# A change to a kernel

A Trainium2 kernel in Tile for eight cores. Each change is traced through the code before it is run; then its result is given, and at the end why.

## The reference

~~~python
import math
import jax, jax.numpy as jnp
from jax import lax
import numpy as np
D_MODEL = 1024
BATCH = 1
SEQ = 2048
DEPTH = 2
HEAD_DIM = 64
N_HEADS_SB = 4
N_HEADS_DIL = 12
W_SB = N_HEADS_SB * HEAD_DIM
W_DIL = N_HEADS_DIL * HEAD_DIM
MIX_WIDTH = W_SB + W_DIL
IN_COLS = 4 * W_SB + 4 * W_DIL
DIL_PATTERNS = ((128, 1), (512, 4), (2048, 16))
ROPE_THETA = 500000.0
ROPE_DIM = HEAD_DIM // 4
BLOCK = 128
EPS = 1e-6
kernel_name = "hybrid_stickbreak_dilated_gated"
def _rmsnorm(x, g):
    xf = x.astype(jnp.float32)
    y = xf * lax.rsqrt(jnp.mean(xf * xf, axis=-1, keepdims=True) + EPS)
    return (y * g.astype(jnp.float32)).astype(x.dtype)
def _partial_rope(x, pos):
    half = ROPE_DIM // 2
    inv_freq = 1.0 / (ROPE_THETA ** (jnp.arange(half, dtype=jnp.float32) * 2.0 / ROPE_DIM))
    ang = pos.astype(jnp.float32)[:, None] * inv_freq[None, :]
    cos = jnp.cos(ang)[None, :, None, :]
    sin = jnp.sin(ang)[None, :, None, :]
    xf = x.astype(jnp.float32)
    x1 = xf[..., :half]
    x2 = xf[..., half:ROPE_DIM]
    rot = jnp.concatenate([x1 * cos - x2 * sin, x2 * cos + x1 * sin], axis=-1)
    return jnp.concatenate([rot, xf[..., ROPE_DIM:]], axis=-1).astype(x.dtype)
def _stick_breaking(q, k, v):
    B, S, H, Dh = q.shape
    nblk = S // BLOCK
    scale = 1.0 / math.sqrt(Dh)
    qt = q.transpose(0, 2, 1, 3)
    kt = k.transpose(0, 2, 1, 3)
    vt = v.transpose(0, 2, 1, 3)
    idx = jnp.arange(BLOCK)
    tri_in = (idx[:, None] > idx[None, :]).astype(jnp.float32)
    blk_idx = jnp.arange(nblk)
    tri_blk = (blk_idx[:, None] > blk_idx[None, :]).astype(jnp.float32)
    outs = []
    for i in range(nblk):
        nk = i + 1
        lk = nk * BLOCK
        qblk = qt[:, :, i * BLOCK:(i + 1) * BLOCK]
        z = jnp.einsum('bhqd,bhkd->bhqk', qblk, kt[:, :, :lk],
                       preferred_element_type=jnp.float32) * scale
        qpos = i * BLOCK + idx
        mask = jnp.arange(lk)[None, :] < qpos[:, None]
        ls_z = jax.nn.log_sigmoid(z)
        log_surv = jnp.where(mask, ls_z - z, 0.0)
        lsb = log_surv.reshape(B, H, BLOCK, nk, BLOCK)
        within = jnp.einsum('bhqnj,js->bhqns', lsb, tri_in,
                            precision=lax.Precision.HIGHEST)
        totals = jnp.sum(lsb, axis=-1)
        later = jnp.einsum('bhqm,mn->bhqn', totals, tri_blk[:nk, :nk],
                           precision=lax.Precision.HIGHEST)
        acc = (within + later[..., None]).reshape(B, H, BLOCK, lk)
        a = jnp.where(mask, jnp.exp(ls_z + acc), 0.0)
        o = jnp.einsum('bhqk,bhkd->bhqd', a, vt[:, :, :lk],
                       preferred_element_type=jnp.float32)
        outs.append(o.astype(q.dtype))
    o = jnp.concatenate(outs, axis=2)
    return o.transpose(0, 2, 1, 3)
def _dilated_window(q, k, v, window, dilation):
    B, S, H, Dh = q.shape
    r = dilation
    span = window // r
    L = S // r
    nb = -(-L // BLOCK)
    Lp = nb * BLOCK
    scale = 1.0 / math.sqrt(Dh)
    def to_blocks(t):
        t = t.reshape(B, L, r, H, Dh).transpose(0, 2, 1, 3, 4)
        t = jnp.pad(t, ((0, 0), (0, 0), (0, Lp - L), (0, 0), (0, 0)))
        return t.reshape(B, r, nb, BLOCK, H, Dh)
    def with_prev(t):
        prev = jnp.concatenate([jnp.zeros_like(t[:, :, :1]), t[:, :, :-1]], axis=2)
        return jnp.concatenate([prev, t], axis=3)
    qb = to_blocks(q)
    kk = with_prev(to_blocks(k))
    vv = with_prev(to_blocks(v))
    i = jnp.arange(BLOCK)[:, None]
    j = jnp.arange(2 * BLOCK)[None, :]
    n = jnp.arange(nb)[:, None, None]
    dist = BLOCK + i - j
    mask = (dist >= 0) & (dist <= span) & ((n > 0) | (j >= BLOCK))
    mask = mask[None, None, :, None]
    s = jnp.einsum('brnqhd,brnkhd->brnhqk', qb, kk,
                   preferred_element_type=jnp.float32) * scale
    s = jnp.where(mask, s, -jnp.inf)
    m = jnp.max(s, axis=-1, keepdims=True)
    p = jnp.exp(s - m)
    l = jnp.sum(p, axis=-1, keepdims=True)
    o = jnp.einsum('brnhqk,brnkhd->brnqhd', p, vv,
                   preferred_element_type=jnp.float32)
    o = o / jnp.transpose(l, (0, 1, 2, 4, 3, 5))
    log_den = (m + jnp.log(l))[..., 0].transpose(0, 1, 2, 4, 3)
    o = o.reshape(B, r, Lp, H, Dh)[:, :, :L].transpose(0, 2, 1, 3, 4).reshape(B, S, H, Dh)
    log_den = log_den.reshape(B, r, Lp, H)[:, :, :L].transpose(0, 2, 1, 3).reshape(B, S, H)
    return o, log_den
def _dilated_mixture(q, k, v):
    outs, dens = [], []
    for window, dilation in DIL_PATTERNS:
        o, ld = _dilated_window(q, k, v, window, dilation)
        outs.append(o)
        dens.append(ld)
    outs = jnp.stack(outs, axis=0)
    alpha = jax.nn.softmax(jnp.stack(dens, axis=0), axis=0)
    return jnp.sum(alpha[..., None] * outs, axis=0).astype(q.dtype)
def setup_float32(seed: int = 0) -> dict:
    key = jax.random.key(0)
    ks = jax.random.split(key, 6)
    x = jax.random.normal(ks[0], (BATCH, SEQ, D_MODEL), jnp.float32)
    norm_g = 1.0 + 0.02 * jax.random.normal(ks[1], (DEPTH, D_MODEL), jnp.float32)
    w_in = jax.random.normal(ks[2], (DEPTH, D_MODEL, IN_COLS), jnp.float32) * D_MODEL ** -0.5
    q_norm_g = 1.0 + 0.02 * jax.random.normal(ks[3], (DEPTH, HEAD_DIM), jnp.float32)
    k_norm_g = 1.0 + 0.02 * jax.random.normal(ks[4], (DEPTH, HEAD_DIM), jnp.float32)
    w_out = jax.random.normal(ks[5], (DEPTH, MIX_WIDTH, D_MODEL), jnp.float32) * (
        MIX_WIDTH ** -0.5 * (2 * DEPTH) ** -0.5)
    return {"x": x, "norm_g": norm_g, "w_in": w_in, "q_norm_g": q_norm_g,
            "k_norm_g": k_norm_g, "w_out": w_out}
def reference_float32(x, norm_g, w_in, q_norm_g, k_norm_g, w_out):
    B, S, _ = x.shape
    pos = jnp.arange(S)
    cuts = np.cumsum([W_SB] * 4 + [W_DIL] * 3).tolist()
    for layer in range(DEPTH):
        h = _rmsnorm(x, norm_g[layer])
        proj = jnp.einsum('bsd,dc->bsc', h, w_in[layer])
        qa, ka, va, ga, qd, kd, vd, gd = jnp.split(proj, cuts, axis=-1)
        heads = lambda t, n: t.reshape(B, S, n, HEAD_DIM)
        oa = _stick_breaking(heads(qa, N_HEADS_SB), heads(ka, N_HEADS_SB), heads(va, N_HEADS_SB))
        oa = oa.reshape(B, S, W_SB) * jax.nn.silu(ga)
        qd = _partial_rope(_rmsnorm(heads(qd, N_HEADS_DIL), q_norm_g[layer]), pos)
        kd = _partial_rope(_rmsnorm(heads(kd, N_HEADS_DIL), k_norm_g[layer]), pos)
        od = _dilated_mixture(qd, kd, heads(vd, N_HEADS_DIL))
        od = od.reshape(B, S, W_DIL) * jax.nn.silu(gd)
        y = jnp.einsum('bsc,cd->bsd', jnp.concatenate([oa, od], axis=-1), w_out[layer])
        x = x + y.astype(x.dtype)
    return x
_drawn_inputs = setup_float32
def setup_float32(seed=0):
    import zlib
    import numpy as np
    out = dict(_drawn_inputs(seed))
    spreads = {}
    factors = {'norm_g': 8.0, 'q_norm_g': 8.0, 'k_norm_g': 8.0}
    for name, (base, spread) in spreads.items():
        noise = np.random.default_rng([zlib.crc32(name.encode()), seed]).standard_normal(out[name].shape)
        drawn = base * np.exp(spread * noise) if base else spread * noise
        out[name] = __import__('jax').numpy.asarray(drawn.astype(out[name].dtype))
    for name, factor in factors.items():
        out[name] = (out[name] * factor).astype(out[name].dtype)
    return out
def setup_inputs():
    return {k: jnp.asarray(v).astype(jnp.bfloat16) for k, v in setup_float32(0).items()}
def reference(**inputs):
    out = reference_float32(**{k: v.astype(jnp.float32) for k, v in inputs.items()})
    return jax.tree.map(lambda v: v.astype(jnp.bfloat16), out)
~~~

## The kernel

This version passes the check below. Parts that the changes do not touch are left out, as marked.

~~~python
import numpy as np
import ml_dtypes
import concourse.bass as bass
from concourse import mybir
from concourse.kernels.custom_comms.mesh import tile_mesh_allgather_device, tile_mesh_alltoall_device
ALL = ("core_a", "core_b", "hbm")
GROUPS = [list(range(8))]
NEG = -1.0e30
EPS = 1e-6
ZMAX = 40.0
def input_shard_spec():
    return {"x": (None, ALL, None)}
def _constants():
    f32 = np.float32
    bf = ml_dtypes.bfloat16
    i = np.arange(128)
    add = lambda ok: np.where(ok, 0.0, NEG)
    def band(q, k):
        d = q[:, None] - k[None, :]
        return (d >= 0) & (d <= 128)
    mask = add(band(128 + i, np.arange(256))).astype(f32)
    t2 = add(band(np.arange(256), i)).T
    t1 = t2[:, :128]
    maskt = np.concatenate([t2, t2, t1, t1, t1, t1], 1).astype(bf)
    mb, mbt, msb = [], [], []
    for par in range(2):
        q = 512 + 2 * i + par
        ks = [384 + i, 512 + i, 640 + i]
        mb.append(add(band(q, np.concatenate(ks))))
        mbt.append(np.concatenate([add(band(q, ks[1])).T, add(band(q, ks[2])).T, add(band(q + 256, ks[2])).T], 1))
        strict = lambda kk: add(q[:, None] > kk[None, :]).T
        msb.append(np.concatenate([strict(ks[1]), strict(ks[2])], 1))
    mb = np.stack(mb).astype(f32)
    mbt = np.stack(mbt).astype(bf)
    msb = np.stack(msb).astype(bf)
    inv = (1.0 / (np.float32(500000.0) ** (np.arange(8, dtype=f32) * np.float32(2.0) / np.float32(16)))).astype(f32)
    ang = np.arange(2048, dtype=f32)[:, None] * inv[None, :]
    C = np.ones((64, 2048), f32)
    S = np.zeros((64, 2048), f32)
# ... lines 40 to 56 left out
    def regroup(n):
        p = np.zeros((128, 128), f32)
        p[i, (i % n) * (128 // n) + i // n] = 1.0
        return p
# ... lines 61 to 66 left out
def kernel(tc, ins, outs):
    nc = tc.nc
    dt = mybir.dt
    f32, fr, f16, b16 = dt.float32, dt.float32r, dt.float16, dt.bfloat16
    AF = mybir.ActivationFunctionType
    OP = mybir.AluOpType
    V, SC, G, PE, SY = nc.vector, nc.scalar, nc.gpsimd, nc.tensor, nc.sync
# ... lines 74 to 82 left out
    with st:
        cp = st.enter_context(tc.sbuf_pool(name="cp", bufs=1))
# ... lines 85 to 87 left out
        po = st.enter_context(tc.psum_pool(name="po", bufs=2))
        dr = st.enter_context(tc.tile_pool(name="dr", bufs=2, space=bass.MemoryType.DRAM))
        def ps_mm(name="mm"):
            return pm.tile([128, 512], f32, name="mm")
        turn = [0]
        def ps_p():
            turn[0] += 1
            return ps_mm() if turn[0] % 2 else po.tile([128, 512], f32, name="o")
        def ps_z():
            return pz.tile([128, 512], f32, name="sz")
        xt = cp.tile([128, 2, 1024], f32, name="xt")
        KA = cp.tile([128, 2048], fr, name="KA")
        KB = cp.tile([128, 2048], fr, name="KB")
        QA = cp.tile([128, 2048], fr, name="QA")
        QB = cp.tile([128, 1024], fr, name="QB")
        KBo = cp.tile([128, 1024], fr, name="KBo")
        KS = cp.tile([128, 2048], fr, name="KS")
        QS = cp.tile([128, 1024], fr, name="QS")
        vrecv = cp.tile([128, 8, 2, 192], f16, name="vrecv")
        grecv = cp.tile([128, 8, 256], f16, name="grecv")
        wp = st.enter_context(tc.sbuf_pool(name="wp", bufs=4))
        rope = cp.tile([128, 2, 256], f32, name="rope")
        mats = cp.tile([128, 640], fr, name="mats")
        mask = cp.tile([128, 256], f32, name="mask")
        maskt = cp.tile([128, 1024], b16, name="maskt")
        mb = cp.tile([128, 384], f32, name="mb")
        mbt = cp.tile([128, 384], b16, name="mbt")
        msb = cp.tile([128, 256], b16, name="msb")
        eyeb = cp.tile([128, 128], b16, name="eyeb")
        eyeh = cp.tile([128, 128], f16, name="eyeh")
        perms = cp.tile([128, 512], f32, name="perms")
        delta = cp.tile([128, 16], f32, name="delta")
        eps = cp.tile([128, 1], f32, name="eps")
        zero = cp.tile([128, 512], f16, name="zero")
        gcol = cp.tile([128, 4], f32, name="gcol")
        gq = cp.tile([128, 4], b16, name="gq")
        gb = cp.tile([128, 2, 1024], b16, name="gb")
        last = {}
        def warm(n, operand):
            p = ps_z()
            for _ in range(n):
                last["pe"] = PE.matmul(p[:], lhsT=operand[:, 0:128], rhs=operand[:, 0:512], start=True, stop=True).ins
        perm, bones, tri, ones, eyer = [mats[:, 128 * k:128 * k + 128] for k in range(5)]
        V.memset(eps[:], EPS)
        CHUNKS = [1792, 3328, 2048, 3584, 2304, 256, 1024, 3840, 1280, 768, 1536, 0, 512, 2560, 2816, 3072]
        W = {}
        def wslice(l, j):
            return w_in[l].rearrange("(k p) c -> p k c", p=128)[:, :, CHUNKS[j]:CHUNKS[j] + 256]
        def prefetch_w(l, j):
            W[l, j] = wp.tile([128, 8, 256], fr, name="wb")
            G.dma_start(out=W[l, j][:], in_=wslice(l, j))
        def load_w(l, j, stage):
            if j >= 16:
                return
            W[l, j] = t = wp.tile([128, 8, 256], fr, name="wb")
# ... lines 143 to 147 left out
        def norm_rows(l, i, src, gb, hT, np_):
            junk = np_.tile([128, 512], fr, name="sq", bufs=1)[:].bitcast(f16)
            h = np_.tile([128, 1024], fr, name="h", bufs=2)
            ss = np_.tile([128, 2], f32, name="ss", bufs=2)
# ... lines 152 to 159 left out
            for half in range(2):
# ... lines 161 to 164 left out
                (SC.copy if half else V.tensor_copy)(hT[:, half * 4:half * 4 + 4, i:256:2],
                                                     p[:].rearrange("p (k f) -> p k f", k=4))
        def v1(t, b, nb=1):
            return t[:, b * 128:(b + nb) * 128]
        def v2(t, res, n, nb=1):
            return t[:, n * 512 + res:(n + nb) * 512:4]
        def v2o(t, e, n, nb=1):
            return t[:, n * 256 + e:(n + nb) * 256:2]
        def v3(t, p):
            return t[:, p::t.shape[1] // 128]
        vslot = v1
        for l in range(2):
            with tc.sbuf_pool(name=f"p1_{l}", bufs=1) as p1, contextlib.ExitStack() as st_l:
                hT = p1.tile([128, 8, 256], fr, name="hT")
                def stage():
                    return p1.tile([128, 8, 256], b16, name="stg", bufs=4)
# ... lines 181 to 218 left out
                def k8(t):
                    return t[0:64].rearrange("p (r f) -> p r f", r=8)
# ... lines 221 to 223 left out
                def a2a(n, src):
                    inc = cc.remote_dma_broadcast_einops(dsts[n], src, remote_sem=cc.sems[n], rearrange="R p S f -> S p R f")
                    cc.wait_inc(cc.sems[n], inc, acquire=[dsts[n]])
                def sbuf_k():
                    return p1.tile([64, 8, 256], fr, name="sk", bufs=3)
# ... lines 229 to 242 left out
                def bc(t):
                    return t.unsqueeze(1).to_broadcast([128, 2, 256])
                def two(t):
                    return t[:].rearrange("p (b f) -> p b f", b=2)
                def qk_norm(p, gc):
                    sq = p1.tile([128, 512], fr, name="sq", bufs=1)
                    qg = p1.tile([128, 512], fr, name="qg", bufs=1)
                    SC.activation(sq[:], p[:], AF.Square)
                    SC.activation(qg[:], p[:], AF.Identity, scale=gc)
                    t1 = p1.tile([128, 512], f32, name="t1", bufs=2)
                    t2 = p1.tile([128, 512], f32, name="t2")
# ... lines 254 to 257 left out
                    rr = p1.tile([128, 512], f32, name="rr", bufs=2)
# ... lines 259 to 264 left out
                def heads(j):
                    return [(4 * (j % 3) + 2 * b + o // 64, o, b) for b in range(2) for o in (0, 64)]
                def parity(t):
                    return t.rearrange("p (c i) -> p i c", i=2)
                gQ, gK = gcol[:, 2 * l:2 * l + 1], gcol[:, 2 * l + 1:2 * l + 2]
                sKA, sKB = sbuf_k(), sbuf_k()
                sG = p1.tile([128, 8, 256], f16, name="sG")
# ... lines 272 to 294 left out
                def g_chunk(j, c):
                    p = proj(j)
                    eg = p1.tile([128, 512], f32, name="t1", bufs=2)
# ... lines 298 to 329 left out
                sQB = p1.tile([64, 8, 128], fr, name="sq2", bufs=2)
# ... lines 331 to 342 left out
                sQS = p1.tile([64, 8, 128], fr, name="sq2", bufs=2)
# ... lines 344 to 349 left out
                sV = p1.tile([128, 8, 2, 192], f16, name="sV")
# ... lines 351 to 366 left out
            with tc.sbuf_pool(name=f"p2_{l}", bufs=1) as p2:
                va = p2.tile([128, 3, 16, 128], f16, name="va")
                vb1 = p2.tile([128, 16, 128], f16, name="vb1")
                vb23 = p2.tile([128, 2, 8, 128], f16, name="vb23")
                vs = p2.tile([128, 16, 128], f16, name="vs")
                wo = p2.tile([128, 8, 1024], b16, name="wo")
                osend = p2.tile([128, 8, 256], f16, name="osend")
                recv = p2.tile([128, 8, 256], f16, name="recv")
# ... lines 375 to 378 left out
                vd = dr.tile([2048, 128], f16, name="vd")
# ... lines 380 to 393 left out
                mA = p2.tile([128, 48], f32, name="mA")
                mB = p2.tile([128, 48], f32, name="mB")
                G.memset(mB[:], 0.0)
                def rowmax(p, off, width, mk, dst):
                    junk = p2.tile([128, 384], b16, name="jk", bufs=2)
                    V.tensor_tensor_reduce(out=junk[:, 0:width], in0=p[:, off:off + width], in1=mk, scale=1.0, scalar=-3.0e38,
                                           op0=OP.add, op1=OP.max, accum_out=dst)
                def combine(m, Q, g):
                    p = ps_mm()
                    pj = perms[:, 0:128] if g == 16 else perms[:, 384:512]
                    PE.matmul(p[0:16, 0:128], lhsT=m[:, 0:16], rhs=pj, start=True, stop=True)
                    PE.matmul(p[0:16, 128:256], lhsT=m[:, 16:32], rhs=perms[:, 128:256], start=True, stop=True)
                    PE.matmul(p[0:16, 256:384], lhsT=m[:, 32:48], rhs=perms[:, 256:384], start=True, stop=True)
                    mt = p2.tile([16, 384], f32, name="mt", bufs=2)
                    V.tensor_copy(mt[:], p[0:16, 0:384])
                    d = dr.tile([16, 384], f32, name="md")
                    SY.dma_start(out=d[:], in_=mt[:])
                    Y = p2.tile([128, 3, 128], f32, name="Y", bufs=2)
                    hi = slice(64, 64 + g)
                    SY.dma_start(out=Y[hi, 0].rearrange("p (b j) -> p b j", b=g), in_=d[0:g, 0:128].rearrange("b (q j) -> q b j", q=g))
                    e = g // 4
                    for a in range(4):
                        SY.dma_start(out=Y[64 + a * e:64 + a * e + e, 1].rearrange("p (n j) -> p n j", n=4),
                                     in_=d[0:4 * e, 128 + 32 * a:160 + 32 * a].rearrange("(e n) j -> e n j", n=4))
                    last["sync"] = SY.dma_start(out=Y[hi, 2], in_=d[0:g, 256:384]).ins
                    V.tensor_tensor(out=Y[hi, 0], in0=Y[hi, 0], in1=Y[hi, 1], op=OP.max)
                    V.tensor_tensor(out=Y[hi, 0], in0=Y[hi, 0], in1=Y[hi, 2], op=OP.max)
                    V.tensor_tensor(out=Q[hi].rearrange("p (j q) -> p j q", q=g),
                                    in0=Y[hi, 0].unsqueeze(2).to_broadcast([g, 128, g]),
                                    in1=delta[hi, 0:g].unsqueeze(1).to_broadcast([g, 128, g]), op=OP.mult)
                def pass1():
                  for p3 in range(0, 16, 4):
                    yield
# ... lines 427 to 487 left out
                def stick():
                    for half in range(2):
                        os_ = pos.tile([128, 512], f32, name="os")
                        A = None
                        mlast = 8 * half + 7
                        for m in range(mlast, -1, -1):
                            yield
                            t0 = max(m // 2, 4 * half)
                            c0 = (t0 - 4 * half) * 128
                            L = 512 - c0
                            qs = slice(t0 * 128, 4 * half * 128 + 512)
                            diag = m // 2 >= 4 * half
                            p = ps_z()
                            PE.matmul(p[:, c0:512], lhsT=v1(KS, m), rhs=QS[:, qs], start=True, stop=not diag, skip_group_check=True)
                            if diag:
                                PE.matmul(p[:, c0:c0 + 128], lhsT=eyeb[:], rhs=msb[:, (m % 2) * 128:(m % 2) * 128 + 128], start=False, stop=True, skip_group_check=True)
                            zc = p2.tile([128, 512], fr, name="zc", bufs=2)
                            V.tensor_scalar(out=zc[:, c0:512], in0=p[:, c0:512], scalar1=ZMAX, scalar2=None, op0=OP.min)
                            e = p2.tile([128, 512], f32, name="e", bufs=2)
                            SC.activation(e[:, c0:512], zc[:, c0:512].bitcast(f32), AF.Exp)
                            sp = p2.tile([128, 512], fr, name="sp", bufs=2)
                            SC.activation(sp[:, c0:512], e[:, c0:512], AF.Ln, bias=1.0)
                            pw = ps_z()
                            PE.matmul(pw[:, c0:512], lhsT=eyer, rhs=zc[:, c0:512], start=True, stop=False, skip_group_check=True)
                            PE.matmul(pw[:, c0:512], lhsT=tri, rhs=sp[:, c0:512], start=False, stop=A is None, skip_group_check=True)
                            if A is not None:
                                ca = A[1]
                                PE.matmul(pw[:, ca:512], lhsT=ones, rhs=A[0][:, ca:512], start=False, stop=True, skip_group_check=True)
                            P = p2.tile([128, 512], f16, name="Ps", bufs=2)
                            SC.activation(P[:, c0:512], pw[:, c0:512], AF.Exp)
                            PE.matmul(os_[:, c0:512], lhsT=vs[:, m, :], rhs=P[:, c0:512], start=(m == mlast), stop=(m == 0), skip_group_check=True)
                            if m > 0:
                                An = p2.tile([128, 512], fr, name="A", bufs=2)
                                if A is None:
                                    G.memset(An[:].bitcast(f32), 0.0)
                                    G.tensor_copy(An[:, c0:512], sp[:, c0:512].bitcast(f32))
                                else:
                                    if A[1] > c0:
                                        G.tensor_copy(An[:, c0:A[1]], sp[:, c0:A[1]].bitcast(f32))
                                    last["pool"] = G.tensor_tensor(out=An[:, A[1]:512], in0=A[0][:, A[1]:512].bitcast(f32), in1=sp[:, A[1]:512].bitcast(f32), op=OP.add).ins
                                A = (An, c0)
                        s = slice(1024 + half * 512, 1024 + half * 512 + 512)
                        V.tensor_tensor(out=osend[64:128, 4 * half:4 * half + 4, 128:256], in0=os_[64:128].rearrange("p (t f) -> p t f", t=4),
                                        in1=grecv[64:128, 4 * half:4 * half + 4, 128:256], op=OP.mult)
                def interleave(a, b, ratio):
                    due = 0.0
                    for _ in a:
                        due += ratio
                        while due >= 1.0:
                            next(b, None)
                            due -= 1.0
                sb_gen = stick()
                interleave(pass1(), sb_gen, 0.35)
                combine(mB, QB, 8)
                for _ in range(3):
                    next(sb_gen, None)
                with tc.issue_after(last["sync"]):
                    for q in range(8):
# ... lines 546 to 553 left out
                def o_bank():
                    o = po.tile([128, 512], f32, name="o")
                    PE.matmul(o[:], lhsT=zero[:, 0:128], rhs=zero[:], start=True, stop=False, skip_group_check=True)
                    return o
                def acc(o, lhsT, rhs):
                    last["pv"] = PE.matmul(o, lhsT=lhsT, rhs=rhs, start=False, stop=False, skip_group_check=True).ins
                def finish(o, orow, lrow, gs, emit):
                    den = p2.tile([128, 512], f32, name="den", bufs=2)
                    rows = slice(orow, orow + 64)
                    SC.activation(den[rows], o[lrow:lrow + 64], AF.Ln)
                    SC.activation(den[rows], den[rows], AF.Exp, scale=-1.0)
                    V.tensor_tensor(out=den[rows].rearrange("p (t f) -> p t f", f=gs.shape[2]), in0=den[rows].rearrange("p (t f) -> p t f", f=gs.shape[2]), in1=gs, op=OP.mult)
                    emit(den[rows])
                def pass2():
                    PA3 = p2.tile([128, 16, 128], f16, name="PA3")
                    for p3 in range(0, 16, 4):
                        yield
                        p = ps_mm()
                        PE.matmul(p[:], lhsT=eyeb[:], rhs=maskt[:, 512:1024], start=True, stop=False, skip_group_check=True)
                        for k in range(4):
                            acc(p[:, k * 128:k * 128 + 128], v3(KA, p3 + k), v3(QA, p3 + k))
                        SC.activation(PA3[:, p3:p3 + 4], p[:].rearrange("p (b f) -> p b f", b=4), AF.Exp)
                    oa = o_bank()
                    for n in range(4):
                        oa_next = o_bank() if n < 3 else None
                        banks = {n: oa, n + 1: oa_next}
                        for q in range(16):
                            acc(oa[:, q::16], va[:, 2, q, :], PA3[:, q, n * 32:n * 32 + 32])
                        def o1(b):
                            return banks[b // 4][:, (b % 4) * 128:(b % 4) * 128 + 128]
                        for b in range(4 * n, 4 * n + 4, 2):
                            yield
                            p = ps_mm()
                            w = 384 if b == 14 else 512
                            PE.matmul(p[:, 0:w], lhsT=eyeb[:], rhs=maskt[:, 0:w], start=True, stop=False, skip_group_check=True)
                            for k in range(2):
                                acc(p[:, k * 256:k * 256 + 128], v1(KA, b + k), v1(QA, b + k))
                                if b + k < 15:
                                    acc(p[:, k * 256 + 128:k * 256 + 256], v1(KA, b + k), v1(QA, b + k + 1))
                            P = p2.tile([128, 512], f16, name="P", bufs=4)
                            SC.activation(P[:, 0:w], p[:, 0:w], AF.Exp)
                            for k in range(2):
# ... lines 596 to 599 left out
                        def o2(res, m):
                            return banks[m][:, res::4]
                        if n < 3:
                            for rp in range(0, 4, 2):
                                yield
                                p = ps_mm()
                                PE.matmul(p[:], lhsT=eyeb[:], rhs=maskt[:, 0:512], start=True, stop=False, skip_group_check=True)
                                for k in range(2):
                                    acc(p[:, k * 256:k * 256 + 256], v2(KA, rp + k, n), v2(QA, rp + k, n, 2))
                                P = p2.tile([128, 512], f16, name="P", bufs=4)
                                SC.activation(P[:], p[:], AF.Exp)
                                for k in range(2):
                                    for d in range(2):
                                        acc(o2(rp + k, n + d), va[:, 1, (rp + k) * 4 + n, :],
                                            P[:, k * 256 + d * 128:k * 256 + d * 128 + 128])
                        else:
                            yield
                            p = ps_mm()
                            PE.matmul(p[:], lhsT=eyeb[:], rhs=maskt[:, 512:1024], start=True, stop=False, skip_group_check=True)
                            for k in range(4):
                                acc(p[:, k * 128:k * 128 + 128], v2(KA, k, 3), v2(QA, k, 3))
                            P = p2.tile([128, 512], f16, name="P", bufs=4)
                            SC.activation(P[:], p[:], AF.Exp)
                            for k in range(4):
                                acc(o2(k, 3), va[:, 1, k * 4 + 3, :], P[:, k * 128:k * 128 + 128])
                        s = slice(n * 512, n * 512 + 512)
                        def emitA(gr, o=oa, n=n):
                            V.tensor_tensor(out=osend[0:64, 2 * n:2 * n + 2].rearrange("p h f -> p (h f)"), in0=o[0:64], in1=gr, op=OP.mult)
                        finish(oa, 0, 64, grecv[0:64, 2 * n:2 * n + 2, :], emitA)
                        oa = oa_next
                    PB3 = p2.tile([128, 8, 128], f16, name="PB3")
                    for p3 in range(0, 8, 4):
                        yield
                        p = ps_mm()
                        PE.matmul(p[:], lhsT=eyeb[:], rhs=maskt[:, 512:1024], start=True, stop=False, skip_group_check=True)
                        for k in range(4):
                            acc(p[:, k * 128:k * 128 + 128], v3(KBo, p3 + k), v3(QB, p3 + k))
                        SC.activation(PB3[:, p3:p3 + 4], p[:].rearrange("p (b f) -> p b f", b=4), AF.Exp)
                    ob = [o_bank(), o_bank()]
                    def ob1(t):
                        return ob[t // 4][:, (t % 4) * 128:(t % 4) * 128 + 128]
                    def ob2(e, n):
                        return ob[n // 2][:, (n % 2) * 256 + e:(n % 2) * 256 + 256:2]
                    for q in range(8):
                        for m in range(2):
                            acc(ob[m][:, q::8], vb23[:, 1, q, :], PB3[:, q, m * 64:m * 64 + 64])
                    for t in range(8):
                        yield
                        p = ps_mm()
                        w = 256 if t == 7 else 384
                        PE.matmul(p[:, 0:w], lhsT=eyeb[:], rhs=mbt[:, 0:w], start=True, stop=False, skip_group_check=True)
                        acc(p[:, 0:128], v1(KB, 2 * t), vslot(QB, t))
                        acc(p[:, 128:256], v1(KB, 2 * t + 1), vslot(QB, t))
                        if t < 7:
                            acc(p[:, 256:384], v1(KB, 2 * t + 1), vslot(QB, t + 1))
                        P = p2.tile([128, 512], f16, name="P", bufs=4)
                        SC.activation(P[:, 0:w], p[:, 0:w], AF.Exp)
                        pv = lambda c: P[:, c * 128:c * 128 + 128]
                        acc(ob1(t), vb1[:, 2 * t, :], pv(0))
                        acc(ob1(t), vb1[:, 2 * t + 1, :], pv(1))
                        if t < 7:
                            acc(ob1(t + 1), vb1[:, 2 * t + 1, :], pv(2))
                    for n in range(3):
                        yield
                        p = ps_mm()
                        PE.matmul(p[:], lhsT=eyeb[:], rhs=maskt[:, 0:512], start=True, stop=False, skip_group_check=True)
                        for e in range(2):
                            acc(p[:, e * 256:e * 256 + 256], v2o(KBo, e, n), v2o(QB, e, n, 2))
                        P = p2.tile([128, 512], f16, name="P", bufs=4)
                        SC.activation(P[:], p[:], AF.Exp)
                        for e in range(2):
                            for d in range(2):
                                acc(ob2(e, n + d), vb23[:, 0, e * 4 + n, :], P[:, e * 256 + d * 128:e * 256 + d * 128 + 128])
                    yield
                    p = ps_mm()
                    PE.matmul(p[:, 0:256], lhsT=eyeb[:], rhs=maskt[:, 512:768], start=True, stop=False, skip_group_check=True)
                    for e in range(2):
                        acc(p[:, e * 128:e * 128 + 128], v2o(KBo, e, 3), v2o(QB, e, 3))
                    P = p2.tile([128, 512], f16, name="P", bufs=4)
                    SC.activation(P[:, 0:256], p[:, 0:256], AF.Exp)
                    for e in range(2):
                        acc(ob2(e, 3), vb23[:, 0, e * 4 + 3, :], P[:, e * 128:e * 128 + 128])
                    for m in range(2):
                        def emitB(gr, o=ob[m], m=m):
                            V.tensor_tensor(out=osend[64:128, 4 * m:4 * m + 4, 0:128], in0=o[64:128].rearrange("p (t f) -> p t f", t=4),
                                            in1=gr.rearrange("p (t f) -> p t f", t=4), op=OP.mult)
                        s = slice(m * 512, m * 512 + 512)
                        finish(ob[m], 64, 0, grecv[64:128, 4 * m:4 * m + 4, 0:128], emitB)
                interleave(pass2(), sb_gen, 0.34)
                for _ in sb_gen:
                    pass
                with tc.issue_after(last["pv"]):
                    warm(22, zero)
                tile_mesh_alltoall_device(tc, recv[:], osend[:], replica_groups=GROUPS)
                for i in range(2):
                    for c in range(2):
                        cs = slice(c * 512, c * 512 + 512)
                        pa, pb = ps_mm(), ps_mm()
                        for k in range(8):
                            PE.matmul(pa[:], lhsT=recv[0:64, k, i:256:2], rhs=wo[0:64, k, cs], start=(k == 0), stop=(k == 7))
                            pr, kind = k % 4, k // 4
                            last["op"] = PE.matmul(pb[:], lhsT=recv[64:128, 2 * pr + i, kind * 128:kind * 128 + 128], rhs=wo[64:128, k, cs], start=(k == 0), stop=(k == 7)).ins
                        V.tensor_tensor(out=xt[:, i, cs], in0=xt[:, i, cs], in1=pa[:], op=OP.add)
                        V.tensor_tensor(out=xt[:, i, cs], in0=xt[:, i, cs], in1=pb[:], op=OP.add)
            if l == 0:
                with tc.issue_after(last["op"]):
                    warm(16, zero)
        with tc.sbuf_pool(name="fin", bufs=1) as fp:
            for i in range(2):
                xo = fp.tile([128, 1024], b16, name="xo", bufs=2)
                V.tensor_copy(xo[:], xt[:, i, :])
                full = fp.tile([128, 8, 1024], b16, name="full", bufs=2)
                tile_mesh_allgather_device(tc, full[:], xo[:], "R p f -> S p R f", replica_groups=GROUPS)
                for R in range(8):
                    rows = out[0, R * 256:R * 256 + 256, :].rearrange("(p i) d -> i p d", i=2)
                    (SY if R % 2 else SC).dma_start(out=rows[i], in_=full[:, R, :])
~~~

## The check

Each version is built for the chip and then run in the instruction-level simulator with its race detector on. The run must end, and the outputs must be finite and agree with the reference within bounds. A version can fail by a data race, a semaphore race, a deadlock, NaN or inf, wrong values, a read of memory that it has not written, or a refusal by the build. The simulator fills memory that was never written with NaN and refuses most reads of bytes that still belong to an earlier tile. Tile gives a tile its slot at its first write; tiles of one tag take their slots in the order in which the code first writes them, while other ready work may be reordered; a deadlock over slots is found when the kernel is built.

## Change 1, to the kernel above

~~~diff
--- before.py
+++ after.py
@@ -21,7 +21,8 @@
     mask = add(band(128 + i, np.arange(256))).astype(f32)
     t2 = add(band(np.arange(256), i)).T
     t1 = t2[:, :128]
-    maskt = np.concatenate([t2, t2, t1, t1, t1, t1], 1).astype(bf)
+    cap = lambda m: np.where(m == 0.0, 2.0, 0.0).astype(np.float16)
+    maskt = cap(np.concatenate([t2, t2, t1, t1, t1, t1], 1))
     mb, mbt, msb = [], [], []
     for par in range(2):
         q = 512 + 2 * i + par
@@ -31,7 +32,7 @@
         strict = lambda kk: add(q[:, None] > kk[None, :]).T
         msb.append(np.concatenate([strict(ks[1]), strict(ks[2])], 1))
     mb = np.stack(mb).astype(f32)
-    mbt = np.stack(mbt).astype(bf)
+    mbt = cap(np.stack(mbt))
     msb = np.stack(msb).astype(bf)
     inv = (1.0 / (np.float32(500000.0) ** (np.arange(8, dtype=f32) * np.float32(2.0) / np.float32(16)))).astype(f32)
     ang = np.arange(2048, dtype=f32)[:, None] * inv[None, :]
@@ -109,9 +110,9 @@
         rope = cp.tile([128, 2, 256], f32, name="rope")
         mats = cp.tile([128, 640], fr, name="mats")
         mask = cp.tile([128, 256], f32, name="mask")
-        maskt = cp.tile([128, 1024], b16, name="maskt")
+        maskt = cp.tile([128, 1024], f16, name="maskt")
         mb = cp.tile([128, 384], f32, name="mb")
-        mbt = cp.tile([128, 384], b16, name="mbt")
+        mbt = cp.tile([128, 384], f16, name="mbt")
         msb = cp.tile([128, 256], b16, name="msb")
         eyeb = cp.tile([128, 128], b16, name="eyeb")
         eyeh = cp.tile([128, 128], f16, name="eyeh")
@@ -173,6 +174,7 @@
         def v3(t, p):
             return t[:, p::t.shape[1] // 128]
         vslot = v1
+        ccs = contextlib.ExitStack()
         for l in range(2):
             with tc.sbuf_pool(name=f"p1_{l}", bufs=1) as p1, contextlib.ExitStack() as st_l:
                 hT = p1.tile([128, 8, 256], fr, name="hT")
@@ -537,7 +539,7 @@
                             next(b, None)
                             due -= 1.0
                 sb_gen = stick()
-                interleave(pass1(), sb_gen, 0.35)
+                interleave(pass1(), sb_gen, 0.55)
                 combine(mB, QB, 8)
                 for _ in range(3):
                     next(sb_gen, None)
@@ -551,47 +553,53 @@
                     with tc.issue_after(last["pool"]):
                         for j in range(4):
                             prefetch_w(1, j)
-                def o_bank():
+                def acc(o, lhsT, rhs, start=False):
+                    last["pv"] = PE.matmul(o, lhsT=lhsT, rhs=rhs, start=start, stop=False, skip_group_check=True).ins
+                def score(p, lhsT, rhs):
+                    PE.matmul(p, lhsT=lhsT, rhs=rhs, start=True, stop=True, skip_group_check=True)
+                def cap(P, m):
+                    V.tensor_tensor(out=P, in0=P, in1=m, op=OP.min)
+                def oa_bank(n):
                     o = po.tile([128, 512], f32, name="o")
-                    PE.matmul(o[:], lhsT=zero[:, 0:128], rhs=zero[:], start=True, stop=False, skip_group_check=True)
+                    for q in range(16):
+                        acc(o[:, q::16], va[:, 2, q, :], PA3[0][:, q, n * 32:n * 32 + 32], start=True)
                     return o
-                def acc(o, lhsT, rhs):
-                    last["pv"] = PE.matmul(o, lhsT=lhsT, rhs=rhs, start=False, stop=False, skip_group_check=True).ins
+                PA3 = [None]
                 def finish(o, orow, lrow, gs, emit):
                     den = p2.tile([128, 512], f32, name="den", bufs=2)
                     rows = slice(orow, orow + 64)
                     SC.activation(den[rows], o[lrow:lrow + 64], AF.Ln)
                     SC.activation(den[rows], den[rows], AF.Exp, scale=-1.0)
-                    V.tensor_tensor(out=den[rows].rearrange("p (t f) -> p t f", f=gs.shape[2]), in0=den[rows].rearrange("p (t f) -> p t f", f=gs.shape[2]), in1=gs, op=OP.mult)
-                    emit(den[rows])
+                    og = p2.tile([128, 512], f32, name="og", bufs=2)
+                    f = gs.shape[2]
+                    V.tensor_tensor(out=og[rows].rearrange("p (t f) -> p t f", f=f), in0=o[rows].rearrange("p (t f) -> p t f", f=f), in1=gs, op=OP.mult)
+                    emit(og[rows], den[rows])
                 def pass2():
-                    PA3 = p2.tile([128, 16, 128], f16, name="PA3")
+                    PA3[0] = p2.tile([128, 16, 128], f16, name="PA3")
                     for p3 in range(0, 16, 4):
                         yield
                         p = ps_mm()
-                        PE.matmul(p[:], lhsT=eyeb[:], rhs=maskt[:, 512:1024], start=True, stop=False, skip_group_check=True)
                         for k in range(4):
-                            acc(p[:, k * 128:k * 128 + 128], v3(KA, p3 + k), v3(QA, p3 + k))
-                        SC.activation(PA3[:, p3:p3 + 4], p[:].rearrange("p (b f) -> p b f", b=4), AF.Exp)
-                    oa = o_bank()
+                            score(p[:, k * 128:k * 128 + 128], v3(KA, p3 + k), v3(QA, p3 + k))
+                        pa3 = PA3[0][:, p3:p3 + 4].rearrange("p b f -> p (b f)")
+                        SC.activation(pa3, p[:], AF.Exp)
+                        cap(pa3, maskt[:, 512:1024])
+                    oa = oa_bank(0)
                     for n in range(4):
-                        oa_next = o_bank() if n < 3 else None
+                        oa_next = oa_bank(n + 1) if n < 3 else None
                         banks = {n: oa, n + 1: oa_next}
-                        for q in range(16):
-                            acc(oa[:, q::16], va[:, 2, q, :], PA3[:, q, n * 32:n * 32 + 32])
                         def o1(b):
                             return banks[b // 4][:, (b % 4) * 128:(b % 4) * 128 + 128]
                         for b in range(4 * n, 4 * n + 4, 2):
                             yield
                             p = ps_mm()
                             w = 384 if b == 14 else 512
-                            PE.matmul(p[:, 0:w], lhsT=eyeb[:], rhs=maskt[:, 0:w], start=True, stop=False, skip_group_check=True)
                             for k in range(2):
-                                acc(p[:, k * 256:k * 256 + 128], v1(KA, b + k), v1(QA, b + k))
-                                if b + k < 15:
-                                    acc(p[:, k * 256 + 128:k * 256 + 256], v1(KA, b + k), v1(QA, b + k + 1))
+                                wk = 256 if b + k < 15 else 128
+                                score(p[:, k * 256:k * 256 + wk], v1(KA, b + k), QA[:, (b + k) * 128:(b + k) * 128 + wk])
                             P = p2.tile([128, 512], f16, name="P", bufs=4)
                             SC.activation(P[:, 0:w], p[:, 0:w], AF.Exp)
+                            cap(P[:, 0:w], maskt[:, 0:w])
                             for k in range(2):
                                 for d in range(2):
                                     if b + k + d < 16:
@@ -603,11 +611,11 @@
                             for rp in range(0, 4, 2):
                                 yield
                                 p = ps_mm()
-                                PE.matmul(p[:], lhsT=eyeb[:], rhs=maskt[:, 0:512], start=True, stop=False, skip_group_check=True)
                                 for k in range(2):
-                                    acc(p[:, k * 256:k * 256 + 256], v2(KA, rp + k, n), v2(QA, rp + k, n, 2))
+                                    score(p[:, k * 256:k * 256 + 256], v2(KA, rp + k, n), v2(QA, rp + k, n, 2))
                                 P = p2.tile([128, 512], f16, name="P", bufs=4)
                                 SC.activation(P[:], p[:], AF.Exp)
+                                cap(P[:], maskt[:, 0:512])
                                 for k in range(2):
                                     for d in range(2):
                                         acc(o2(rp + k, n + d), va[:, 1, (rp + k) * 4 + n, :],
@@ -615,101 +623,98 @@
                         else:
                             yield
                             p = ps_mm()
-                            PE.matmul(p[:], lhsT=eyeb[:], rhs=maskt[:, 512:1024], start=True, stop=False, skip_group_check=True)
                             for k in range(4):
-                                acc(p[:, k * 128:k * 128 + 128], v2(KA, k, 3), v2(QA, k, 3))
+                                score(p[:, k * 128:k * 128 + 128], v2(KA, k, 3), v2(QA, k, 3))
                             P = p2.tile([128, 512], f16, name="P", bufs=4)
                             SC.activation(P[:], p[:], AF.Exp)
+                            cap(P[:], maskt[:, 512:1024])
                             for k in range(4):
                                 acc(o2(k, 3), va[:, 1, k * 4 + 3, :], P[:, k * 128:k * 128 + 128])
                         s = slice(n * 512, n * 512 + 512)
-                        def emitA(gr, o=oa, n=n):
-                            V.tensor_tensor(out=osend[0:64, 2 * n:2 * n + 2].rearrange("p h f -> p (h f)"), in0=o[0:64], in1=gr, op=OP.mult)
+                        def emitA(og, rec, n=n):
+                            G.tensor_tensor(out=osend[0:64, 2 * n:2 * n + 2].rearrange("p h f -> p (h f)"), in0=og, in1=rec, op=OP.mult)
                         finish(oa, 0, 64, grecv[0:64, 2 * n:2 * n + 2, :], emitA)
                         oa = oa_next
                     PB3 = p2.tile([128, 8, 128], f16, name="PB3")
                     for p3 in range(0, 8, 4):
                         yield
                         p = ps_mm()
-                        PE.matmul(p[:], lhsT=eyeb[:], rhs=maskt[:, 512:1024], start=True, stop=False, skip_group_check=True)
                         for k in range(4):
-                            acc(p[:, k * 128:k * 128 + 128], v3(KBo, p3 + k), v3(QB, p3 + k))
-                        SC.activation(PB3[:, p3:p3 + 4], p[:].rearrange("p (b f) -> p b f", b=4), AF.Exp)
-                    ob = [o_bank(), o_bank()]
+                            score(p[:, k * 128:k * 128 + 128], v3(KBo, p3 + k), v3(QB, p3 + k))
+                        pb3 = PB3[:, p3:p3 + 4].rearrange("p b f -> p (b f)")
+                        SC.activation(pb3, p[:], AF.Exp)
+                        cap(pb3, maskt[:, 512:1024])
+                    ob = []
+                    for m in range(2):
+                        ob.append(po.tile([128, 512], f32, name="o"))
+                        for q in range(8):
+                            acc(ob[m][:, q::8], vb23[:, 1, q, :], PB3[:, q, m * 64:m * 64 + 64], start=True)
                     def ob1(t):
                         return ob[t // 4][:, (t % 4) * 128:(t % 4) * 128 + 128]
                     def ob2(e, n):
                         return ob[n // 2][:, (n % 2) * 256 + e:(n % 2) * 256 + 256:2]
-                    for q in range(8):
-                        for m in range(2):
-                            acc(ob[m][:, q::8], vb23[:, 1, q, :], PB3[:, q, m * 64:m * 64 + 64])
+                    def finishB(m):
+                        def emitB(og, rec):
+                            V.tensor_tensor(out=osend[64:128, 4 * m:4 * m + 4, 0:128], in0=og.rearrange("p (t f) -> p t f", t=4),
+                                            in1=rec.rearrange("p (t f) -> p t f", t=4), op=OP.mult)
+                        finish(ob[m], 64, 0, grecv[64:128, 4 * m:4 * m + 4, 0:128], emitB)
+                    for n in range(4):
+                        yield
+                        p = ps_mm()
+                        P = p2.tile([128, 512], f16, name="P", bufs=4)
+                        nd, w = (2, 512) if n < 3 else (1, 256)
+                        for e in range(2):
+                            score(p[:, e * nd * 128:(e + 1) * nd * 128], v2o(KBo, e, n), v2o(QB, e, n, nd))
+                        SC.activation(P[:, 0:w], p[:, 0:w], AF.Exp)
+                        cap(P[:, 0:w], maskt[:, 0:512] if n < 3 else maskt[:, 512:768])
+                        for e in range(2):
+                            for d in range(nd):
+                                c0 = (e * nd + d) * 128
+                                acc(ob2(e, n + d), vb23[:, 0, e * 4 + n, :], P[:, c0:c0 + 128])
                     for t in range(8):
                         yield
                         p = ps_mm()
                         w = 256 if t == 7 else 384
-                        PE.matmul(p[:, 0:w], lhsT=eyeb[:], rhs=mbt[:, 0:w], start=True, stop=False, skip_group_check=True)
-                        acc(p[:, 0:128], v1(KB, 2 * t), vslot(QB, t))
-                        acc(p[:, 128:256], v1(KB, 2 * t + 1), vslot(QB, t))
-                        if t < 7:
-                            acc(p[:, 256:384], v1(KB, 2 * t + 1), vslot(QB, t + 1))
+                        score(p[:, 0:128], v1(KB, 2 * t), vslot(QB, t))
+                        score(p[:, 128:w], v1(KB, 2 * t + 1), QB[:, t * 128:t * 128 + w - 128])
                         P = p2.tile([128, 512], f16, name="P", bufs=4)
                         SC.activation(P[:, 0:w], p[:, 0:w], AF.Exp)
-                        pv = lambda c: P[:, c * 128:c * 128 + 128]
-                        acc(ob1(t), vb1[:, 2 * t, :], pv(0))
-                        acc(ob1(t), vb1[:, 2 * t + 1, :], pv(1))
+                        cap(P[:, 0:w], mbt[:, 0:w])
+                        acc(ob1(t), vb1[:, 2 * t, :], P[:, 0:128])
+                        acc(ob1(t), vb1[:, 2 * t + 1, :], P[:, 128:256])
                         if t < 7:
-                            acc(ob1(t + 1), vb1[:, 2 * t + 1, :], pv(2))
-                    for n in range(3):
-                        yield
-                        p = ps_mm()
-                        PE.matmul(p[:], lhsT=eyeb[:], rhs=maskt[:, 0:512], start=True, stop=False, skip_group_check=True)
-                        for e in range(2):
-                            acc(p[:, e * 256:e * 256 + 256], v2o(KBo, e, n), v2o(QB, e, n, 2))
-                        P = p2.tile([128, 512], f16, name="P", bufs=4)
-                        SC.activation(P[:], p[:], AF.Exp)
-                        for e in range(2):
-                            for d in range(2):
-                                acc(ob2(e, n + d), vb23[:, 0, e * 4 + n, :], P[:, e * 256 + d * 128:e * 256 + d * 128 + 128])
-                    yield
-                    p = ps_mm()
-                    PE.matmul(p[:, 0:256], lhsT=eyeb[:], rhs=maskt[:, 512:768], start=True, stop=False, skip_group_check=True)
-                    for e in range(2):
-                        acc(p[:, e * 128:e * 128 + 128], v2o(KBo, e, 3), v2o(QB, e, 3))
-                    P = p2.tile([128, 512], f16, name="P", bufs=4)
-                    SC.activation(P[:, 0:256], p[:, 0:256], AF.Exp)
-                    for e in range(2):
-                        acc(ob2(e, 3), vb23[:, 0, e * 4 + 3, :], P[:, e * 128:e * 128 + 128])
-                    for m in range(2):
-                        def emitB(gr, o=ob[m], m=m):
-                            V.tensor_tensor(out=osend[64:128, 4 * m:4 * m + 4, 0:128], in0=o[64:128].rearrange("p (t f) -> p t f", t=4),
-                                            in1=gr.rearrange("p (t f) -> p t f", t=4), op=OP.mult)
-                        s = slice(m * 512, m * 512 + 512)
-                        finish(ob[m], 64, 0, grecv[64:128, 4 * m:4 * m + 4, 0:128], emitB)
+                            acc(ob1(t + 1), vb1[:, 2 * t + 1, :], P[:, 256:384])
+                        if t == 3:
+                            finishB(0)
+                    finishB(1)
                 interleave(pass2(), sb_gen, 0.34)
                 for _ in sb_gen:
                     pass
                 with tc.issue_after(last["pv"]):
                     warm(22, zero)
                 tile_mesh_alltoall_device(tc, recv[:], osend[:], replica_groups=GROUPS)
+                if l == 1:
+                    full = [wp.tile([128, 8, 256], fr, name="wb")[:].bitcast(b16) for _ in range(4)]
+                    fin = ccs.enter_context(tc.collective(replica_groups=GROUPS, shared_outs=full, sems=4, stream="fin"))
                 for i in range(2):
                     for c in range(2):
                         cs = slice(c * 512, c * 512 + 512)
-                        pa, pb = ps_mm(), ps_mm()
+                        pa, pb = ps_p(), ps_p()
                         for k in range(8):
                             PE.matmul(pa[:], lhsT=recv[0:64, k, i:256:2], rhs=wo[0:64, k, cs], start=(k == 0), stop=(k == 7))
                             pr, kind = k % 4, k // 4
                             last["op"] = PE.matmul(pb[:], lhsT=recv[64:128, 2 * pr + i, kind * 128:kind * 128 + 128], rhs=wo[64:128, k, cs], start=(k == 0), stop=(k == 7)).ins
                         V.tensor_tensor(out=xt[:, i, cs], in0=xt[:, i, cs], in1=pa[:], op=OP.add)
-                        V.tensor_tensor(out=xt[:, i, cs], in0=xt[:, i, cs], in1=pb[:], op=OP.add)
+                        if l == 0:
+                            V.tensor_tensor(out=xt[:, i, cs], in0=xt[:, i, cs], in1=pb[:], op=OP.add)
+                        else:
+                            n = 2 * i + c
+                            xo = p2.tile([128, 512], b16, name="xo", bufs=4)
+                            V.tensor_tensor(out=xo[:], in0=xt[:, i, cs], in1=pb[:], op=OP.add)
+                            inc = fin.remote_dma_broadcast_einops(full[n], xo[:], remote_sem=fin.sems[n], repeat="R p f -> S p R f")
+                            fin.wait_inc(fin.sems[n], inc, acquire=[full[n]])
+                            (SC if c else SY).dma_start(out=out[0].rearrange("(r p i) d -> i p r d", r=8, i=2)[i, :, :, cs], in_=full[n])
+            ccs.close()
             if l == 0:
                 with tc.issue_after(last["op"]):
                     warm(16, zero)
-        with tc.sbuf_pool(name="fin", bufs=1) as fp:
-            for i in range(2):
-                xo = fp.tile([128, 1024], b16, name="xo", bufs=2)
-                V.tensor_copy(xo[:], xt[:, i, :])
-                full = fp.tile([128, 8, 1024], b16, name="full", bufs=2)
-                tile_mesh_allgather_device(tc, full[:], xo[:], "R p f -> S p R f", replica_groups=GROUPS)
-                for R in range(8):
-                    rows = out[0, R * 256:R * 256 + 256, :].rearrange("(p i) d -> i p d", i=2)
-                    (SY if R % 2 else SC).dma_start(out=rows[i], in_=full[:, R, :])
~~~

### Trace

1. Hunks in order.
- `_constants`: `maskt` and `mbt` become f16 tables of 2.0 (kept) and 0.0 (masked); the tiles change from b16 to f16, same bytes.
- `ccs` is a new ExitStack.
- The `interleave(pass1(), ...)` ratio goes from 0.35 to 0.55.
- `o_bank` (a zeroing matmul over the whole `o` bank) goes; `oa_bank` starts a bank with 16 strided matmuls. `score`, `cap` and tile tag `og` are new.
- `finish` multiplies by the gate out of PSUM into `og`, then `emit(og, den)`.
- `pass2`: mask matmuls go, scores use start=True, `cap` follows each Exp, `emitA` moves to GpSimd, and the B loops are reordered with `ob` started by 8 strided matmuls.
- Tail: `ps_p` for pa/pb, four `wb` tiles as `full`, a collective "fin" with 4 semaphores, `xo` in p2, and the "fin" pool removed.

2. Tables. `cap(m)` maps 0.0 to 2.0 and NEG to 0.0, shapes [128,1024] and [2,128,384]. The lines that load them into `maskt` and `mbt` are left out. `mbt[:, 0:w]` with w=256 or 384 and `maskt[:, 512:768]` lie inside the tiles. `V.tensor_tensor` with two f16 SBUF inputs, both from partition 0, is legal, and both start in one quadrant.

3. Ratio 0.55. `stick` yields 8 + 16 = 24 times; `next(b, None)` tolerates exhaustion, and the rest is drained by `for _ in sb_gen`. The stick reads KS, QS, vs and msb, none of which comes from `pass1` as printed. `pass1` is partly left out. Tag `Ps` and PSUM tag `sz` keep their order of first writes. Closed.

4. `score` in a shared bank. b=0: two matmuls, columns 0:256 and 256:512, each start=True, stop=True. The second clears the bank's written bits but no data, and nothing accumulates there afterwards, so Exp reads correct data. For b=14, k=1: wk=128 and columns 256:384 are written, w=384. t=7: `p[:, 128:256]` with `QB[:, 896:1024]`. The columns read match the columns written.

5. Can the unmasked Exp overflow? Earlier a masked score was about -1e30 and Exp gave 0. Now a masked key has score minus the maximum over permitted keys. The gains are multiplied by 8 for q and k, so each vector's norm is about 64, and the scaled score spreads by about 64·64/8/8 = 64. A masked key can beat the permitted maximum by well over 11, and exp(11.1) exceeds f16's 65504. So P can hold inf. `OP.min` with 0.0 gives 0 for inf, so the final P is finite, and for kept keys it is about 1 at most and below 2. The inf still sits in P between `SC.activation(P...)` and `cap`; whether the check objects to it there is not shown. It is an infinity on the way.

6. Bank start. `oa_bank(0)` runs q = 0..15 of `acc(o[:, q::16], va[:, 2, q, :], ..., start=True)`. Does each start touch only its own 32 columns? The Trainium skill's PSUM page states that a first matmul clears the written bits of the whole 2 KiB bank on the quadrants written, and sets bits only for the columns it addresses.
- q=0: all bits clear, then columns 0,16,...,496 set; data written.
- q=1: all bits clear again, so columns 0,16,... lose their bits but keep data; columns 1,17,... set.
- q=15: only columns 15,31,...,511 end with bits set.
So 480 of 512 columns hold the pattern-3 sum with a clear bit.

7. What follows in that bank? For b=0 the loop issues `acc` with start=False into `o1(0)`, columns 0:128. Where the bit is clear the matmul overwrites; only columns 15, 31, ... add. The pattern-3 contribution of 15 queries in 16 is thus replaced by the first pattern-1 product. Later pattern-1 and pattern-2 products then add properly. In the next bank (`oa_next`) it happens at the first product, of pattern 1 or pattern 2, that reaches each column, and so for n=1, 2 and 3.

8. Does the printed code use the same bank-wide clear? In `stick`, mlast=7 gives c0=384, and start=True writes only columns 384:512; m=5 writes from c0=256 with start=False and needs columns 256:384 clear from that start. On a bank reused from earlier work this only works with a bank-wide clear. The old `o_bank` had one start over 512 columns, which left all bits set. The new block lost that.

9. The B banks. `ob[0]` and `ob[1]` each take 8 starts over `q::8`; after q=7 only columns 7,15,... keep bits. The n loop then writes `ob2(0, 0)`, columns 0:256:2, with start=False and overwrites; 7 of 8 columns lose pattern 3.

10. Is the damage finite? `finish` takes Ln of the denominator rows. In `combine` the tensor `Y[hi, 0]` is the max over all three patterns (`op=OP.max` twice), and that shared maximum is what Q's extra rows carry into the scores; the K-side rows are in lines left out. Where the maximum belongs to a pattern-3 key outside patterns 1 and 2, the remaining P values are exp(second maximum minus maximum). With a spread near 64 over about 129 keys per pattern, gaps above 17 are common, and exp(-17) is about 4e-8, which rounds to a tiny f16 subnormal, and by -18 to 0. The denominator then is exactly 0 in a bank that lost its pattern-3 term.

11. Follow the zero: `SC.activation(den, ..., AF.Ln)` gives -inf for 0; `AF.Exp, scale=-1.0` gives +inf. `og` = 0·gate = 0. `emitA` multiplies 0 by inf, NaN, into `osend`; `emitB` likewise. The Trainium skill describes a special result per function for ±0 but not Ln's value, so -inf is the ordinary logarithm's. If Ln(0) were finite, the values would be finite and wrong instead. Before the change the permitted maximum always contributed about 1, so the denominator could not vanish.

12. Slots of `po`, 2 buffers: oa(0), oa(1), then oa(2) after `finish` of oa(0), oa(3) after oa(1); ob[0] and ob[1] take those of oa(2) and oa(3), whose readers precede them. No cycle.

13. GpSimd in `emitA` reads `og` and `den`, both SBUF; PSUM is read only by V and SC. `og[rows]` at rows 0:64 or 64:128 is written by `finish` first. Legal.

14. Tail. A `wb` tile is [128,8,256] at 4 bytes, viewed b16 as [128,8,512]; `xo` is [128,512], `fin.sems[n]` is one per n=0..3, and `wait_inc` names `full[n]` before the output DMA. Four tiles in four slots follow the last weights. `ps_p` alternates pm and po, and the finishes precede it. The collective's inner code is not printed. Nothing here comes ahead of the attention fault.

15. Forecast: the bank-wide clear in `oa_bank` and the `ob` loop drops pattern 3 for most queries on every schedule. With these gains that leaves zero denominators, so inf and then NaN; unmasked Exp also puts inf into P before `cap`, still earlier. Finite wrong values are the runner-up, should Ln(0) or the overflow stay finite. No race or build refusal was found ahead of it.

Verdict before the run: it produces NaN or inf (chance of passing: 6 in 100).

### Result

The version produced NaN or inf.

~~~text
concourse.bass_interp.WorkerFailure: Worker process crashed during simulation: 1 (exit code 1), 2 (exit code 1), 3 (exit code 1), 4 (exit code 1), 5 (exit code 1), 6 (exit code 1), 7 (exit code 1), 8 (exit code 1)
Worker 1 raised bass_rust.NonfiniteError: dt.float32@mm_1550_set:[[512, 128], [1, 512]]_acted has 9 nonfinite elements, 0.01373291015625%
(The other workers' errors are in this exception's `raised`, and on stderr.)
~~~

## Trying a fix

Step 5: nine of the 65536 values that an Exp makes from PSUM tile `mm_1550` are nonfinite, before `cap` runs. A repair must bound scores before every Exp in `pass2`. Steps 6 to 9 hold too, so each bank of `oa_bank` and `ob` may keep only its first start.

~~~diff
--- before.py
+++ after.py
@@ -558,10 +558,12 @@
                 def score(p, lhsT, rhs):
                     PE.matmul(p, lhsT=lhsT, rhs=rhs, start=True, stop=True, skip_group_check=True)
-                def cap(P, m):
+                def cap(P, p, m):
+                    V.tensor_scalar(out=p, in0=p, scalar1=10.0, scalar2=None, op0=OP.min)
+                    SC.activation(P, p, AF.Exp)
                     V.tensor_tensor(out=P, in0=P, in1=m, op=OP.min)
                 def oa_bank(n):
                     o = po.tile([128, 512], f32, name="o")
                     for q in range(16):
-                        acc(o[:, q::16], va[:, 2, q, :], PA3[0][:, q, n * 32:n * 32 + 32], start=True)
+                        acc(o[:, q::16], va[:, 2, q, :], PA3[0][:, q, n * 32:n * 32 + 32], start=(q == 0))
                     return o
                 PA3 = [None]
@@ -583,6 +585,5 @@
                             score(p[:, k * 128:k * 128 + 128], v3(KA, p3 + k), v3(QA, p3 + k))
                         pa3 = PA3[0][:, p3:p3 + 4].rearrange("p b f -> p (b f)")
-                        SC.activation(pa3, p[:], AF.Exp)
-                        cap(pa3, maskt[:, 512:1024])
+                        cap(pa3, p[:], maskt[:, 512:1024])
                     oa = oa_bank(0)
                     for n in range(4):
@@ -599,6 +600,5 @@
                                 score(p[:, k * 256:k * 256 + wk], v1(KA, b + k), QA[:, (b + k) * 128:(b + k) * 128 + wk])
                             P = p2.tile([128, 512], f16, name="P", bufs=4)
-                            SC.activation(P[:, 0:w], p[:, 0:w], AF.Exp)
-                            cap(P[:, 0:w], maskt[:, 0:w])
+                            cap(P[:, 0:w], p[:, 0:w], maskt[:, 0:w])
                             for k in range(2):
                                 for d in range(2):
@@ -615,6 +615,5 @@
                                     score(p[:, k * 256:k * 256 + 256], v2(KA, rp + k, n), v2(QA, rp + k, n, 2))
                                 P = p2.tile([128, 512], f16, name="P", bufs=4)
-                                SC.activation(P[:], p[:], AF.Exp)
-                                cap(P[:], maskt[:, 0:512])
+                                cap(P[:], p[:], maskt[:, 0:512])
                                 for k in range(2):
                                     for d in range(2):
@@ -627,6 +626,5 @@
                                 score(p[:, k * 128:k * 128 + 128], v2(KA, k, 3), v2(QA, k, 3))
                             P = p2.tile([128, 512], f16, name="P", bufs=4)
-                            SC.activation(P[:], p[:], AF.Exp)
-                            cap(P[:], maskt[:, 512:1024])
+                            cap(P[:], p[:], maskt[:, 512:1024])
                             for k in range(4):
                                 acc(o2(k, 3), va[:, 1, k * 4 + 3, :], P[:, k * 128:k * 128 + 128])
@@ -643,11 +641,10 @@
                             score(p[:, k * 128:k * 128 + 128], v3(KBo, p3 + k), v3(QB, p3 + k))
                         pb3 = PB3[:, p3:p3 + 4].rearrange("p b f -> p (b f)")
-                        SC.activation(pb3, p[:], AF.Exp)
-                        cap(pb3, maskt[:, 512:1024])
+                        cap(pb3, p[:], maskt[:, 512:1024])
                     ob = []
                     for m in range(2):
                         ob.append(po.tile([128, 512], f32, name="o"))
                         for q in range(8):
-                            acc(ob[m][:, q::8], vb23[:, 1, q, :], PB3[:, q, m * 64:m * 64 + 64], start=True)
+                            acc(ob[m][:, q::8], vb23[:, 1, q, :], PB3[:, q, m * 64:m * 64 + 64], start=(q == 0))
                     def ob1(t):
                         return ob[t // 4][:, (t % 4) * 128:(t % 4) * 128 + 128]
@@ -666,6 +663,5 @@
                         for e in range(2):
                             score(p[:, e * nd * 128:(e + 1) * nd * 128], v2o(KBo, e, n), v2o(QB, e, n, nd))
-                        SC.activation(P[:, 0:w], p[:, 0:w], AF.Exp)
-                        cap(P[:, 0:w], maskt[:, 0:512] if n < 3 else maskt[:, 512:768])
+                        cap(P[:, 0:w], p[:, 0:w], maskt[:, 0:512] if n < 3 else maskt[:, 512:768])
                         for e in range(2):
                             for d in range(nd):
@@ -679,6 +675,5 @@
                         score(p[:, 128:w], v1(KB, 2 * t + 1), QB[:, t * 128:t * 128 + w - 128])
                         P = p2.tile([128, 512], f16, name="P", bufs=4)
-                        SC.activation(P[:, 0:w], p[:, 0:w], AF.Exp)
-                        cap(P[:, 0:w], mbt[:, 0:w])
+                        cap(P[:, 0:w], p[:, 0:w], mbt[:, 0:w])
                         acc(ob1(t), vb1[:, 2 * t, :], P[:, 0:128])
                         acc(ob1(t), vb1[:, 2 * t + 1, :], P[:, 128:256])
~~~

Exp of at most 10 is about 22026, finite in f16, and kept scores near or below 0 are untouched. The clamp writes f32 back to PSUM in place and takes no space. With one start per bank, later columns overwrite clear bits and set them, so pattern 3 stays. The risk is a fault in the new tail, whose collective was never reached. Chance of passing: 77 in 100.

The patched version passed the check.

The run confirms that the patched version, not run on a chip, passes. It does not test the two halves apart, so neither the clamp at 10.0 nor `start=(q == 0)` is proven alone. The patch cures the reported fault: scores are bounded before each of their Exps, and masking still follows Exp. The clamp answers the simulator's check and changes no final value of P, since `OP.min` already turned a masked inf into 0; `start=(q == 0)` is the half that mends what a chip would also compute wrongly. It gives up one more in-place VectorE pass over PSUM per score tile. No other printed place needs mending.

## Why change 1 failed

The rule comes from the message: the simulator objects to a nonfinite ScalarE result itself, before any later `OP.min` can mend it. The row maximum covers permitted keys only, so a masked score can lie far above it. Before the change the `eyeb` matmul with `maskt` or `mbt` protected these lines: it added about -1e30 to a masked score before Exp, which then gave 0.

On a chip only the checker objects to this inf: `OP.min` with 0.0 or 2.0 makes it finite before any matmul reads it.

The trace in hindsight. Step 5 decided it. Step 15 led with zero denominators and put this inf beside them; the message confirms the Exp and says nothing of the Ln chain of steps 10 and 11; whether the Ln of an earlier bank had already run is not shown. Step 5's overflow limit, "exp(11.1) exceeds f16's 65504", likely is not what fired: the message names float32, whose limit for Exp is near 88.7.

Steps 6 to 9 are sound; the patched version lacks that fault, having `start=(q == 0)` in both places, though no run tested it alone. Whether Ln(0) would have led to NaN is not run. Step 5's open doubt, whether an inf before `cap` is objected to, is settled. Step 10's shared maximum partly rests on left-out lines.

To carry over. When a mask moves from before an Exp to after it, bound the Exp's input for masked entries too, because the maximum covers only permitted keys and the simulator checks the activation result itself.
